# SSD decay path: exponent with per-partition bias on ScalarE, clamp fused with the CB mask multiply, and dt folded into the transposed x tiles

A Trainium2 kernel in Tile, reviewed for correctness before it was run.

## The reference

~~~python
import math
import jax, jax.numpy as jnp
from jax import lax
import numpy as np
D_MODEL = 1024
BATCH = 1
SEQ = 256
DEPTH = 2
ATT_HEAD_DIM = 64
ATT_HEADS = D_MODEL // ATT_HEAD_DIM
ATT_WIDTH = ATT_HEADS * ATT_HEAD_DIM
ROT_DIM = ATT_HEAD_DIM // 4
ROPE_THETA = 500000.0
MOBA_BLOCK = 256
MOBA_TOPK = 3
MOBA_Q_CHUNK = 16
SSM_EXPAND = 2
D_INNER = SSM_EXPAND * D_MODEL
SSM_HEAD_DIM = 64
SSM_HEADS = D_INNER // SSM_HEAD_DIM
SSM_GROUPS = 8
SSM_STATE = 128
SSM_CONV = 4
SSM_CHUNK = 256
XBC_DIM = D_INNER + 2 * SSM_GROUPS * SSM_STATE
D_FF = 4 * D_MODEL
ALPHA = (2 * DEPTH) ** 0.25
BETA = (8 * DEPTH) ** -0.25
LN_EPS = 1e-5
RMS_EPS = 1e-5
IN_SPLITS = (ATT_WIDTH, ATT_WIDTH, ATT_WIDTH, D_INNER, XBC_DIM, SSM_HEADS, D_MODEL, D_MODEL)
IN_WIDTH = sum(IN_SPLITS)
kernel_name = 'moba_ssd_gated_hybrid_deepnorm'
def _split(a, sizes):
    offsets = [int(o) for o in np.cumsum(sizes)[:-1]]
    return jnp.split(a, offsets, axis=-1)
def _pad_seq(t, s_pad):
    widths = [(0, 0)] * t.ndim
    widths[1] = (0, s_pad - t.shape[1])
    return jnp.pad(t, widths)
def layer_norm(x, g, b):
    xf = x.astype(jnp.float32)
    mu = xf.mean(-1, keepdims=True)
    var = jnp.square(xf - mu).mean(-1, keepdims=True)
    return ((xf - mu) * lax.rsqrt(var + LN_EPS) * g.astype(jnp.float32) + b.astype(jnp.float32)).astype(x.dtype)
def partial_rope(t, positions):
    half = ROT_DIM // 2
    inv_freq = ROPE_THETA ** (-jnp.arange(0, ROT_DIM, 2, dtype=jnp.float32) / ROT_DIM)
    ang = positions.astype(jnp.float32)[..., None] * inv_freq
    cos = jnp.cos(ang)[:, :, None, :]
    sin = jnp.sin(ang)[:, :, None, :]
    tf = t.astype(jnp.float32)
    x1, x2 = tf[..., :half], tf[..., half:ROT_DIM]
    out = jnp.concatenate([x1 * cos - x2 * sin, x2 * cos + x1 * sin, tf[..., ROT_DIM:]], axis=-1)
    return out.astype(t.dtype)
def moba_attention(q, k, v):
    bsz, nh, s, hd = q.shape
    nblk = -(-s // MOBA_BLOCK)
    s_pad = nblk * MOBA_BLOCK
    pad = ((0, 0), (0, 0), (0, s_pad - s), (0, 0))
    q, k, v = jnp.pad(q, pad), jnp.pad(k, pad), jnp.pad(v, pad)
    kb = k.reshape(bsz, nh, nblk, MOBA_BLOCK, hd)
    vb = v.reshape(bsz, nh, nblk, MOBA_BLOCK, hd)
    k_mean = kb.astype(jnp.float32).mean(axis=3)
    gate = jnp.einsum('bhsd,bhnd->bhsn', q.astype(jnp.float32), k_mean)
    q_blk = jnp.arange(s_pad) // MOBA_BLOCK
    past = jnp.arange(nblk)[None, :] < q_blk[:, None]
    gate = jnp.where(past, gate, -jnp.inf)
    topk = min(MOBA_TOPK, nblk)
    _, sel = lax.top_k(gate, topk)
    nq = s_pad // MOBA_Q_CHUNK
    q_c = jnp.moveaxis(q.reshape(bsz, nh, nq, MOBA_Q_CHUNK, hd), 2, 0)
    sel_c = jnp.moveaxis(sel.reshape(bsz, nh, nq, MOBA_Q_CHUNK, topk), 2, 0)
    bi = jnp.arange(bsz)[:, None, None, None]
    hi = jnp.arange(nh)[None, :, None, None]
    scale = hd ** -0.5
    n_sel = topk * MOBA_BLOCK
    def attend(args):
        ci, qc, selc = args
        qpos = ci * MOBA_Q_CHUNK + jnp.arange(MOBA_Q_CHUNK)
        own = (ci * MOBA_Q_CHUNK) // MOBA_BLOCK
        k_sel = kb[bi, hi, selc]
        v_sel = vb[bi, hi, selc]
        k_own = lax.dynamic_index_in_dim(kb, own, axis=2, keepdims=False)
        v_own = lax.dynamic_index_in_dim(vb, own, axis=2, keepdims=False)
        s_sel = jnp.einsum('bhqd,bhqtkd->bhqtk', qc, k_sel).reshape(bsz, nh, MOBA_Q_CHUNK, n_sel)
        s_own = jnp.einsum('bhqd,bhkd->bhqk', qc, k_own)
        valid_sel = jnp.arange(topk)[None, :] < (qpos // MOBA_BLOCK)[:, None]
        valid_sel = jnp.repeat(valid_sel, MOBA_BLOCK, axis=1)
        valid_own = (own * MOBA_BLOCK + jnp.arange(MOBA_BLOCK))[None, :] <= qpos[:, None]
        valid = jnp.concatenate([valid_sel, valid_own], axis=1)
        scores = jnp.concatenate([s_sel, s_own], axis=-1).astype(jnp.float32) * scale
        probs = jax.nn.softmax(jnp.where(valid, scores, -jnp.inf), axis=-1)
        p_sel = probs[..., :n_sel].reshape(bsz, nh, MOBA_Q_CHUNK, topk, MOBA_BLOCK).astype(v.dtype)
        p_own = probs[..., n_sel:].astype(v.dtype)
        return (jnp.einsum('bhqtk,bhqtkd->bhqd', p_sel, v_sel)
                + jnp.einsum('bhqk,bhkd->bhqd', p_own, v_own))
    out = lax.map(attend, (jnp.arange(nq), q_c, sel_c))
    out = jnp.moveaxis(out, 0, 2).reshape(bsz, nh, s_pad, hd)
    return out[:, :, :s]
def causal_dwconv(u, w, bias):
    kw = w.shape[0]
    out = lax.conv_general_dilated(
        u, w[:, None, :].astype(u.dtype), window_strides=(1,), padding=[(kw - 1, 0)],
        dimension_numbers=('NWC', 'WIO', 'NWC'), feature_group_count=u.shape[-1])
    return out + bias.astype(u.dtype)
def ssd_chunked(xs, dt, a, bm, cm):
    f32 = jnp.float32
    bsz, l, h, p = xs.shape
    g, n = bm.shape[2], bm.shape[3]
    hg = h // g
    q = SSM_CHUNK
    nc = l // q
    xdt = (xs.astype(f32) * dt[..., None]).reshape(bsz, nc, q, g, hg, p)
    a_dt = (dt * a).reshape(bsz, nc, q, g, hg).transpose(0, 1, 3, 4, 2)
    a_cs = jnp.cumsum(a_dt, axis=-1)
    bc = bm.astype(f32).reshape(bsz, nc, q, g, n)
    cc = cm.astype(f32).reshape(bsz, nc, q, g, n)
    causal = jnp.tril(jnp.ones((q, q), dtype=bool))
    seg = a_cs[..., :, None] - a_cs[..., None, :]
    decay = jnp.where(causal, jnp.exp(jnp.where(causal, seg, 0.0)), 0.0)
    cb = jnp.einsum('bclgn,bcsgn->bcgls', cc, bc)
    y_diag = jnp.einsum('bcgkls,bcsgkp->bclgkp', cb[:, :, :, None] * decay, xdt)
    decay_states = jnp.exp(a_cs[..., -1:] - a_cs)
    xw = xdt * decay_states.transpose(0, 1, 4, 2, 3)[..., None]
    states = jnp.einsum('bcsgn,bcsgkp->bcgkpn', bc, xw)
    chunk_decay = jnp.exp(a_cs[..., -1])
    def step(carry, inp):
        st, dec = inp
        return carry * dec[..., None, None] + st, carry
    init = jnp.zeros((bsz, g, hg, p, n), f32)
    _, prev = lax.scan(step, init, (jnp.moveaxis(states, 1, 0), jnp.moveaxis(chunk_decay, 1, 0)))
    prev = jnp.moveaxis(prev, 0, 1)
    y_off = (jnp.einsum('bclgn,bcgkpn->bclgkp', cc, prev)
             * jnp.exp(a_cs).transpose(0, 1, 4, 2, 3)[..., None])
    return (y_diag + y_off).reshape(bsz, l, h, p)
def gated_rmsnorm(y, z, w):
    hf = y.astype(jnp.float32) * jax.nn.silu(z.astype(jnp.float32))
    hgp = hf.reshape(*hf.shape[:-1], SSM_GROUPS, D_INNER // SSM_GROUPS)
    hgp = hgp * lax.rsqrt(jnp.mean(jnp.square(hgp), axis=-1, keepdims=True) + RMS_EPS)
    return hgp.reshape(hf.shape) * w.astype(jnp.float32)
def mamba2_branch(z, xbc, dt_raw, conv_w, conv_b, dt_bias, a_log, d_skip, ssm_norm_w):
    bsz, s, _ = xbc.shape
    xbc = jax.nn.silu(causal_dwconv(xbc, conv_w, conv_b))
    xs, bm, cm = _split(xbc, (D_INNER, SSM_GROUPS * SSM_STATE, SSM_GROUPS * SSM_STATE))
    dt = jax.nn.softplus(dt_raw.astype(jnp.float32) + dt_bias.astype(jnp.float32))
    a = -jnp.exp(a_log.astype(jnp.float32))
    s_pad = -(-s // SSM_CHUNK) * SSM_CHUNK
    xh = xs.reshape(bsz, s, SSM_HEADS, SSM_HEAD_DIM)
    y = ssd_chunked(_pad_seq(xh, s_pad), _pad_seq(dt, s_pad), a,
                    _pad_seq(bm.reshape(bsz, s, SSM_GROUPS, SSM_STATE), s_pad),
                    _pad_seq(cm.reshape(bsz, s, SSM_GROUPS, SSM_STATE), s_pad))[:, :s]
    y = y + xh.astype(jnp.float32) * d_skip.astype(jnp.float32)[:, None]
    return gated_rmsnorm(y.reshape(bsz, s, D_INNER), z, ssm_norm_w).astype(xbc.dtype)
def hybrid_mixer(x, positions, w_in, conv_w, conv_b, dt_bias, a_log, d_skip, ssm_norm_w,
                 w_attn_proj, w_ssm_proj, w_out):
    bsz, s, _ = x.shape
    q, k, v, z, xbc, dt_raw, g_att, g_ssm = _split(x @ w_in, IN_SPLITS)
    heads = (bsz, s, ATT_HEADS, ATT_HEAD_DIM)
    q = partial_rope(q.reshape(heads), positions).transpose(0, 2, 1, 3)
    k = partial_rope(k.reshape(heads), positions).transpose(0, 2, 1, 3)
    v = v.reshape(heads).transpose(0, 2, 1, 3)
    att = moba_attention(q, k, v).transpose(0, 2, 1, 3).reshape(bsz, s, ATT_WIDTH)
    y_ssm = mamba2_branch(z, xbc, dt_raw, conv_w, conv_b, dt_bias, a_log, d_skip, ssm_norm_w)
    merged = (jax.nn.sigmoid(g_att) * (att @ w_attn_proj)
              + jax.nn.sigmoid(g_ssm) * (y_ssm @ w_ssm_proj))
    return merged @ w_out
def squared_relu_mlp(h, w_up, w_down):
    return jnp.square(jax.nn.relu(h @ w_up)) @ w_down
def setup_inputs(seed: int = 0) -> dict:
    key = jax.random.key(seed)
    ks = jax.random.split(key, 20)
    f32 = jnp.float32
    def nrm(k, shape, scale):
        return jax.random.normal(k, shape, f32) * scale
    x = jax.random.normal(ks[0], (BATCH, SEQ, D_MODEL), f32)
    start = jax.random.randint(ks[1], (BATCH, 1), 0, 1024)
    positions = (start + jnp.arange(SEQ)[None, :]).astype(jnp.int32)
    ln1_g = 1.0 + nrm(ks[2], (DEPTH, D_MODEL), 0.02)
    ln1_b = nrm(ks[3], (DEPTH, D_MODEL), 0.02)
    w_in = nrm(ks[4], (DEPTH, D_MODEL, IN_WIDTH), D_MODEL ** -0.5)
    conv_w = nrm(ks[5], (DEPTH, SSM_CONV, XBC_DIM), SSM_CONV ** -0.5)
    conv_b = nrm(ks[6], (DEPTH, XBC_DIM), 0.01)
    u = jax.random.uniform(ks[7], (DEPTH, SSM_HEADS), f32)
    dt0 = jnp.exp(u * (math.log(0.1) - math.log(0.001)) + math.log(0.001))
    dt_bias = dt0 + jnp.log(-jnp.expm1(-dt0))
    a_log = jnp.log(jax.random.uniform(ks[8], (DEPTH, SSM_HEADS), f32, 1.0, 16.0))
    d_skip = 1.0 + nrm(ks[9], (DEPTH, SSM_HEADS), 0.1)
    ssm_norm_w = 1.0 + nrm(ks[10], (DEPTH, D_INNER), 0.02)
    w_attn_proj = nrm(ks[11], (DEPTH, ATT_WIDTH, D_MODEL), BETA * ATT_WIDTH ** -0.5)
    w_ssm_proj = nrm(ks[12], (DEPTH, D_INNER, D_MODEL), BETA * D_INNER ** -0.5)
    w_out = nrm(ks[13], (DEPTH, D_MODEL, D_MODEL), BETA * D_MODEL ** -0.5)
    ln2_g = 1.0 + nrm(ks[14], (DEPTH, D_MODEL), 0.02)
    ln2_b = nrm(ks[15], (DEPTH, D_MODEL), 0.02)
    w_up = nrm(ks[16], (DEPTH, D_MODEL, D_FF), D_MODEL ** -0.5)
    w_down = nrm(ks[17], (DEPTH, D_FF, D_MODEL), BETA * D_FF ** -0.5)
    return {'x': x, 'positions': positions, 'ln1_g': ln1_g, 'ln1_b': ln1_b, 'w_in': w_in,
            'conv_w': conv_w, 'conv_b': conv_b, 'dt_bias': dt_bias, 'a_log': a_log,
            'd_skip': d_skip, 'ssm_norm_w': ssm_norm_w, 'w_attn_proj': w_attn_proj,
            'w_ssm_proj': w_ssm_proj, 'w_out': w_out, 'ln2_g': ln2_g, 'ln2_b': ln2_b,
            'w_up': w_up, 'w_down': w_down}
def reference(x, positions, ln1_g, ln1_b, w_in, conv_w, conv_b, dt_bias, a_log, d_skip,
              ssm_norm_w, w_attn_proj, w_ssm_proj, w_out, ln2_g, ln2_b, w_up, w_down):
    for i in range(DEPTH):
        mix = hybrid_mixer(x, positions, w_in[i], conv_w[i], conv_b[i], dt_bias[i], a_log[i],
                           d_skip[i], ssm_norm_w[i], w_attn_proj[i], w_ssm_proj[i], w_out[i])
        x = layer_norm(ALPHA * x + mix, ln1_g[i], ln1_b[i])
        x = layer_norm(ALPHA * x + squared_relu_mlp(x, w_up[i], w_down[i]), ln2_g[i], ln2_b[i])
    return x
_drawn_inputs = setup_inputs
def setup_inputs(seed=0):
    import zlib
    import numpy as np
    out = dict(_drawn_inputs(seed))
    spreads = {}
    factors = {'conv_b': 8.0, 'd_skip': 5.714, 'ssm_norm_w': 22.735, 'w_attn_proj': 3.102}
    for name, (base, spread) in spreads.items():
        noise = np.random.default_rng([zlib.crc32(name.encode()), seed]).standard_normal(out[name].shape)
        drawn = base * np.exp(spread * noise) if base else spread * noise
        out[name] = __import__('jax').numpy.asarray(drawn.astype(out[name].dtype))
    for name, factor in factors.items():
        out[name] = (out[name] * factor).astype(out[name].dtype)
    return out
~~~

## The kernel before

This version passed the check below.

Parts that the change does not touch are left out, as marked.

~~~python
import math
from collections import defaultdict
from contextlib import ExitStack
import numpy as np
import concourse.bass as bass
import concourse.tile as tile
from concourse import mybir
from concourse._compat import with_exitstack
F32 = mybir.dt.float32
F32R = mybir.dt.float32r
I32 = mybir.dt.int32
AF = mybir.ActivationFunctionType
OP = mybir.AluOpType
D = 1024
S = 256
DEPTH = 2
ALPHA = float(np.float32((2 * DEPTH) ** 0.25))
EPS = 1e-5
NEG = -1.0e30
KD = D // 128
CHUNK = 512
NP = 32 * 5 + 16 + 16
HALVES = 185
HALF = 1024
KF = 32
SLOTS = 370
LATE = 79
U_BUFS = 31
Y_BUFS = 4
LOAD_AHEAD = 8
LOW_AHEAD = 4
START = -10
SS0, SS_STRIDE = 72, 6.75
SS_AT = tuple(int(SS0 + SS_STRIDE * (2 * g + 1)) + 6 for g in range(8))
AT_S = (98, 111, 118, 125, 132, 138, 145, 152)
AT_V = (111, 125, 132, 138, 145, 152, 159, 165)
# ... lines 37 to 51 left out
def trunk(ctx: ExitStack, tc: tile.TileContext, x, xT, pos, w, pch, hp, lnp, out):
    nc = tc.nc
    PSUM = bass.MemoryType.PSUM
    consts = ctx.enter_context(tc.tile_pool(name="consts", bufs=1))
    sb = ctx.enter_context(tc.tile_pool(name="sb", bufs=1))
    ps = ctx.enter_context(tc.tile_pool(name="ps", bufs=1, space=PSUM))
    dram = ctx.enter_context(tc.tile_pool(name="dram", bufs=1, space=bass.MemoryType.DRAM))
# ... lines 59 to 64 left out
    W = {}
# ... lines 66 to 74 left out
    def u_tile(name, dt=F32, shape=(128, 2, CHUNK)):
        return sb.tile(list(shape), dt, name=name, tag="u", bufs=U_BUFS)
    def new_acc(name):
        return ps.tile([128, CHUNK], F32, name=name, tag="acc", bufs=4)
    def new_yav(name):
        return ps.tile([128, CHUNK], F32, name=name, tag="yav", bufs=2)
    def new_tmp(name):
        return ps.tile([128, CHUNK], F32, name=name, tag="tmp", bufs=2)
    raws = {}
    def pieces(key):
        return (slice(0, 512), slice(512, HALF)) if key == (0, 0) else (slice(0, HALF),)
    def load_half(key):
        L, h = key
# ... lines 88 to 90 left out
    def high_half(key):
        L, h = key
        hi = u_tile(f"whi{L}_{h}", F32R, (128, HALF))
        for c in pieces(key):
            nc.scalar.copy(out=hi[:, c], in_=raws[key][:, c])
        W[key] = hi
    def low_half(key):
# ... lines 98 to 100 left out
        for c in pieces(key):
            nc.vector.tensor_tensor(out=lo[:, c], in0=raw[:, c], in1=W[key][:, c].bitcast(F32), op=OP.subtract)
        W[key] = (W[key], lo)
    def need(L, h, s, early=None):
        low = s - LOW_AHEAD if early is None else early
        lows[low].append((L, h))
        highs[low - 2].append((L, h))
        loads[low - 2 - LOAD_AHEAD].append((L, h))
    def mm3(o, xh, xl, wh, wl, first, last):
        nc.tensor.matmul(o, xh, wh, start=first, stop=False)
        nc.tensor.matmul(o, xh, wl, start=False, stop=False)
        nc.tensor.matmul(o, xl, wh, start=False, stop=last)
    def cols(base, L, h0, src, alloc, nk=KD, outer_from=None, quiet=False):
        g = {}
        outer_from = nk if outer_from is None else outer_from
        def one(t, k):
            if "o" not in g:
# ... lines 118 to 132 left out
        for t in range(2):
            for k in range(outer_from, nk, 2):
                if t == 0:
                    need(L, h0 + k // 2, s, base - 12 + k if quiet else None)
                slots[s] = (slot, [(t, k), (t, k + 1)])
                s += 1
# ... lines 139 to 169 left out
    ident = consts.tile([128, 128], F32, name="ident")
# ... lines 171 to 173 left out
    cmask = consts.tile([128, 384], F32, name="cmask")
    amask = consts.tile([128, 384], F32, name="amask")
    mhalf = consts.tile([128, 8], F32, name="mhalf")
    ones = consts.tile([128, 128], F32R, name="ones")
    def late_consts():
# ... lines 179 to 185 left out
        nc.gpsimd.memset(mhalf, -0.5)
        nc.vector.tensor_scalar(out=ones, in0=ident, scalar1=0.0, scalar2=1.0, op0=OP.mult, op1=OP.add)
    x_tok = consts.tile([128, 2, D], F32, name="x_tok")
    def new_x(name):
        return (sb.tile([128, KD, S], F32R, name=name + "h", tag="xh", bufs=1),
                sb.tile([128, KD, S], F32R, name=name + "l", tag="xl", bufs=1))
    X = {}
# ... lines 193 to 198 left out
    def split_x(j, a=0, b=2):
        k = slice(2 * j + a, 2 * j + b)
        hi = X[0][0][:, k, :]
        nc.scalar.copy(out=hi, in_=xraw[j][:, a:b])
        nc.vector.tensor_tensor(out=X[0][1][:, k, :], in0=xraw[j][:, a:b], in1=hi.bitcast(F32), op=OP.subtract)
    def load_x_tok():
        nc.gpsimd.dma_start(out=x_tok, in_=x.rearrange("(t p) d -> p t d", p=128))
    cos2 = consts.tile([128, 2, 16], F32, name="cos2")
    sin2 = consts.tile([128, 2, 16], F32, name="sin2")
    R = {}
    def rope_load():
        R["posi"] = consts.tile([128, 2], I32, name="posi")
        nc.gpsimd.dma_start(out=R["posi"], in_=pos)
        R["invf"] = consts.tile([128, 8], F32, name="invf")
        for j in range(8):
            nc.gpsimd.memset(R["invf"][:, j:j + 1], float(np.float32(500000.0 ** (-2.0 * j / 16.0))))
        for n in ("ang", "nrev"):
            R[n] = consts.tile([128, 2, 8], F32, name=n)
    def rope_angles():
        posf = consts.tile([128, 2], F32, name="posf")
        ang, nrev, MAGIC = R["ang"], R["nrev"], 12582912.0
        nc.vector.tensor_copy(posf, R["posi"])
        for t in range(2):
            nc.vector.tensor_scalar(out=ang[:, t, :], in0=R["invf"], scalar1=posf[:, t:t + 1], scalar2=None,
                                    op0=OP.mult)
        nc.vector.tensor_scalar(out=nrev, in0=ang, scalar1=1.0 / (2.0 * math.pi), scalar2=MAGIC,
                                op0=OP.mult, op1=OP.add)
        nc.vector.tensor_scalar(out=nrev, in0=nrev, scalar1=MAGIC, scalar2=None, op0=OP.subtract)
    def rope_reduce(a, b):
        ang, nrev = R["ang"], R["nrev"]
        for p in _two_pi_pieces(8, 6)[a:b]:
            nc.vector.scalar_tensor_tensor(out=ang, in0=nrev, scalar=-p, in1=ang, op0=OP.mult, op1=OP.add)
    def rope_sin():
        ang = R["ang"]
        nc.vector.tensor_scalar(out=ang, in0=ang, scalar1=3.1415925, scalar2=-3.1415925, op0=OP.min, op1=OP.max)
        nc.scalar.activation(sin2[:, :, 8:16], ang, AF.Sin)
    def rope_cos():
        ang, nrev = R["ang"], R["nrev"]
        nc.vector.tensor_scalar(out=sin2[:, :, 0:8], in0=sin2[:, :, 8:16], scalar1=-1.0, scalar2=None, op0=OP.mult)
        nc.vector.scalar_tensor_tensor(out=nrev, in0=ang, scalar=-1.0, in1=ang, op0=OP.mult, op1=OP.min)
        nc.vector.tensor_scalar(out=nrev, in0=nrev, scalar1=math.pi / 2, scalar2=None, op0=OP.add)
        for h in range(2):
            nc.scalar.activation(cos2[:, :, 8 * h:8 * h + 8], nrev, AF.Sin)
    def split_psum(s, hi, lo, src):
        nc.scalar.copy(out=hi, in_=src)
        if s is None:
            nc.vector.tensor_tensor(out=lo, in0=src, in1=hi.bitcast(F32), op=OP.subtract)
            return
        at(s, lambda: nc.vector.tensor_tensor(out=lo, in0=src, in1=hi.bitcast(F32), op=OP.subtract))
    def new_T(name):
        return (u_tile(name + "h", F32R, (128, 4, S)), u_tile(name + "l", F32R, (128, 4, S)))
    def transpose_half(s, dst, src, t, j, name):
        tp = new_tmp(name).rearrange("p (k s) -> p k s", k=4)
        for k in range(4):
            nc.tensor.transpose(tp[:, k, :], src[:, k * 128:k * 128 + 128], ident)
        split_psum(s, dst[0][:, j:j + 4, t * 128:t * 128 + 128], dst[1][:, j:j + 4, t * 128:t * 128 + 128], tp)
    def transpose_pair(src, c, name):
        tp = new_tmp(name).rearrange("p (k s) -> p k s", k=2)
        for k in range(2):
            for t in range(2):
                nc.tensor.transpose(tp[:, k, t * 128:t * 128 + 128],
                                    src[:, t, c + k * 128:c + k * 128 + 128], ident)
        return tp
    def rstd_of(dst, src, n):
        nc.gpsimd.tensor_tensor(out=dst, in0=src, in1=mhalf[:, 0:n], op=OP.pow)
    class Norm:
# ... lines 265 to 267 left out
        def part(self, t, n, bn=True):
            if n == 0:
                self.st[t] = sb.tile([128, 2, 6], F32, name=f"{self.name}st{t}", tag="st", bufs=3)
                self.mv[t] = sb.tile([128, 4], F32, name=f"{self.name}mv{t}", tag="mv", bufs=3)
            xs = x_tok[:, t, n * CHUNK:n * CHUNK + CHUNK]
            nc.vector.scalar_tensor_tensor(out=xs, in0=xs, scalar=ALPHA, in1=self.mix(n, t),
                                           op0=OP.mult, op1=OP.add)
            if bn:
                self.bn(t, n)
        def bn(self, t, n):
            nc.vector.bn_stats(out=self.st[t][:, n, :], in_=x_tok[:, t, n * CHUNK:n * CHUNK + CHUNK])
        def stats(self, t):
            mv = self.mv[t]
            nc.vector.bn_aggr(out=mv[:, 0:2], in_=self.st[t])
            nc.vector.tensor_scalar(out=mv[:, 2:3], in0=mv[:, 1:2], scalar1=EPS, scalar2=None, op0=OP.add)
            rstd_of(mv[:, 3:4], mv[:, 2:3], 1)
        def scale(self, t, ns=(0, 1)):
            mv, gb = self.mv[t], self.gb()
            for n in ns:
                xs = x_tok[:, t, n * CHUNK:n * CHUNK + CHUNK]
                nc.vector.scalar_tensor_tensor(out=xs, in0=xs, scalar=mv[:, 0:1], in1=gb[n][:, 0, :],
                                               op0=OP.subtract, op1=OP.mult)
                nc.vector.scalar_tensor_tensor(out=xs, in0=xs, scalar=mv[:, 3:4], in1=gb[n][:, 1, :],
                                               op0=OP.mult, op1=OP.add)
                if self.final:
                    eng = nc.sync if n == 0 else nc.scalar
                    eng.dma_start(out=out[t * 128:t * 128 + 128, n * CHUNK:n * CHUNK + CHUNK], in_=xs)
        def turn(self, t, n):
            transpose_half(None, X[self.xn], x_tok[:, t, n * CHUNK:n * CHUNK + CHUNK], t, 4 * n,
                           f"{self.name}x{t}{n}")
    def load_ln(dst, L, which):
# ... lines 299 to 304 left out
    def plan_layer(L):
        B = L * SLOTS
        P = {}
        def load_params():
            P["pc"] = sb.tile([128, NP], F32, name=f"pc{L}", tag="pc", bufs=2)
            nc.gpsimd.dma_start(out=P["pc"], in_=pch[L])
            P["hp"] = sb.tile([128, 2, 32], F32, name=f"hpt{L}", tag="hpt", bufs=2)
# ... lines 312 to 315 left out
        xsrc = lambda k: (X[2 * L][0], X[2 * L][1], k)
        def gemm_ct(o, h, half, src=None, k0=None, nh=1):
            wh, wl = W[L, h]
            src = src or xsrc
            k0 = 4 * half if k0 is None else k0
            for i in range(4):
                k, c = k0 + i, (4 * half + i) * 128
# ... lines 323 to 331 left out
        def dt_evac():
            P["dtc"] = sb.tile([32, S], F32, name=f"dtc{L}", tag="csT", bufs=2)
            nc.scalar.copy(out=P["dtc"], in_=P["dtp"][0:32, 0:S])
        def dt_tok():
            dtp = new_tmp(f"dtt{L}")
            for t in range(2):
                nc.tensor.transpose(dtp[:, t * 32:t * 32 + 32], P["dtc"][:, t * 128:t * 128 + 128],
                                    ident[0:32, 0:32])
            P["dtp"] = dtp
        def dt_softplus():
            hpt, dtp = P["hp"], P["dtp"]
            aneg = sb.tile([128, 32], F32, name=f"aneg{L}", tag="aneg", bufs=1)
            dt = sb.tile([128, 2, 32], F32, name=f"dt{L}", tag="dt", bufs=2)
            dw = sb.tile([128, 4, 64], F32, name=f"dw{L}", tag="dw", bufs=1)
            P["dt"] = dt
            dt2 = dt.rearrange("p t h -> p (t h)")
            nc.vector.tensor_tensor(out=dt, in0=dtp[:, 0:64].rearrange("p (t h) -> p t h", t=2),
                                    in1=hpt[:, 0, :].unsqueeze(1).to_broadcast([128, 2, 32]), op=OP.add)
            nc.vector.scalar_tensor_tensor(out=dw[:, 0, :], in0=dt2, scalar=-1.0, in1=dt2, op0=OP.mult, op1=OP.min)
            nc.scalar.activation(aneg, hpt[:, 1, :], AF.Exp)
            nc.scalar.activation(dw[:, 0, :], dw[:, 0, :], AF.Exp)
            nc.vector.tensor_scalar(out=aneg, in0=aneg, scalar1=-1.0, scalar2=None, op0=OP.mult)
            nc.vector.tensor_scalar(out=dw[:, 1, :], in0=dw[:, 0, :], scalar1=2.0, scalar2=None, op0=OP.add)
            nc.vector.reciprocal(out=dw[:, 1, :], in_=dw[:, 1, :])
            nc.vector.tensor_tensor(out=dw[:, 1, :], in0=dw[:, 0, :], in1=dw[:, 1, :], op=OP.mult)
            nc.vector.tensor_tensor(out=dw[:, 2, :], in0=dw[:, 1, :], in1=dw[:, 1, :], op=OP.mult)
            nc.vector.tensor_scalar(out=dw[:, 3, :], in0=dw[:, 2, :], scalar1=2.0 / 15.0, scalar2=None, op0=OP.mult)
            for j in (13, 11, 9, 7, 5, 3):
                nc.vector.scalar_tensor_tensor(out=dw[:, 3, :], in0=dw[:, 3, :], scalar=2.0 / j, in1=dw[:, 2, :],
                                               op0=OP.add, op1=OP.mult)
            nc.vector.scalar_tensor_tensor(out=dw[:, 3, :], in0=dw[:, 3, :], scalar=2.0, in1=dw[:, 1, :],
                                           op0=OP.add, op1=OP.mult)
            nc.vector.scalar_tensor_tensor(out=dt2, in0=dt2, scalar=0.0, in1=dw[:, 3, :], op0=OP.max, op1=OP.add)
            adt = sb.tile([128, 2, 32], F32, name=f"adt{L}", tag="adt", bufs=1)
            P["adt"] = adt
            nc.vector.tensor_tensor(out=adt, in0=dt, in1=aneg.unsqueeze(1).to_broadcast([128, 2, 32]), op=OP.mult)
        def dt_sums():
            adt = P["adt"]
            csp = new_tmp(f"csp{L}")
            nc.tensor.matmul(csp[0:32, 0:256], adt[:, 0, :], cmask[:, 0:256], start=True, stop=False)
            nc.tensor.matmul(csp[0:32, 128:256], adt[:, 1, :], cmask[:, 0:128], start=False, stop=True)
            csT = sb.tile([32, S], F32, name=f"csT{L}", tag="csT", bufs=2)
            nc.scalar.copy(out=csT, in_=csp[0:32, 0:256])
            P["csT"] = csT
            P["csd"] = dram.tile([32, S], F32, name=f"csd{L}", tag="csd", bufs=2)
            nc.sync.dma_start(out=P["csd"], in_=csT)
        def dt_turn():
            ctp = new_tmp(f"ctp{L}")
            for t in range(2):
                nc.tensor.transpose(ctp[:, t * 32:t * 32 + 32], P["csT"][:, t * 128:t * 128 + 128],
                                    ident[0:32, 0:32])
            cst = sb.tile([128, 2, 32], F32, name=f"cst{L}", tag="cst", bufs=2)
            nc.vector.tensor_copy(cst.rearrange("p t h -> p (t h)"), ctp[:, 0:64])
            P["cst"] = cst
        need(L, 4, B + 8)
        for half in range(2):
            slots[B + 8 + half] = (dt_slot, half)
        at(B + 10, dt_evac)
        at(B + 12, dt_tok)
        at(B + 12, dt_softplus)
        at(B + 17, dt_sums)
        at(B + 27, dt_turn)
        busy.update(B + i for i in (12, 17, 27))
        XB = B + 10
        cacc, c4s = {}, {}
        def conv_slot(i, half):
            if half == 0:
                cacc[i] = new_acc(f"acc_x{L}_{i}")
            gemm_ct(cacc[i][:, 0:S], 5 + i, half)
        def conv_taps(i, first):
            if i % 4 == 0 and first:
                c4s[i // 4] = u_tile(f"cv{L}_{i // 4}", shape=(128, 4, S))
            pc, c, o = P["pc"], c4s[i // 4][:, i % 4, :], cacc[i][:, 0:S]
            q = i * 5
            if first:
                nc.scalar.activation(c, o, AF.Identity, scale=pc[:, q + 3:q + 4], bias=pc[:, q + 4:q + 5])
                return
            for j in range(3):
                d = 3 - j
                nc.vector.scalar_tensor_tensor(out=c[:, d:S], in0=o[:, 0:S - d], scalar=pc[:, q + j:q + j + 1],
                                               in1=c[:, d:S], op0=OP.mult, op1=OP.add)
        def conv_silu(b):
            nc.scalar.activation(c4s[b], c4s[b], AF.Silu)
        xs_t, cbm = {}, {}
        def xs_turn(b, t):
            if t == 0:
                xs_t[b] = u_tile(f"xs{L}{b}")
            tp = new_tmp(f"xtp{L}{b}{t}")
            for i in range(4):
                nc.tensor.transpose(tp[:, i * 128:i * 128 + 128], c4s[b][:, i, t * 128:t * 128 + 128], ident)
            nc.scalar.copy(out=xs_t[b][:, t, :], in_=tp)
        def cb_make(g):
            c4 = c4s[4 + g // 2]
            bt, ct = c4[:, 2 * (g % 2), :], c4[:, 2 * (g % 2) + 1, :]
            cp = new_tmp(f"cbp{L}{g}")
            nc.tensor.matmul(cp[:, 0:256], bt[:, 0:128], ct, start=True, stop=True)
            nc.tensor.matmul(cp[:, 256:384], bt[:, 128:256], ct[:, 128:256], start=True, stop=True)
            cbm[g] = sb.tile([128, 384], F32, name=f"cb{L}{g}", tag="cb", bufs=8)
            nc.vector.tensor_tensor(out=cbm[g], in0=cp[:, 0:384], in1=cmask, op=OP.mult)
        for i in range(32):
            need(L, 5 + i, XB + 2 * i)
            for half in range(2):
                slots[XB + 2 * i + half] = (conv_slot, i, half)
            at(XB + 2 * i + 2, conv_taps, i, True)
            at(XB + 2 * i + 3, conv_taps, i, False)
        for b in range(8):
            r = XB + 8 * b + 8
            at(r + 2, conv_silu, b)
            for j in range(2):
                if b < 4:
                    at(res(r + 7 + j), xs_turn, b, j)
                else:
                    at(res(r + 5 + j), cb_make, 2 * (b - 4) + j)
        T = {}
        def qk_evac(which, c, f):
            tk = T[which + "s", c] = u_tile(f"{which}s{L}{c}")
            for t in range(2):
                nc.scalar.copy(out=tk[:, t, :], in_=f.tile[t])
        def qk_rope(which, c):
            tk = T[which + "s", c]
            rt = sb.tile([128, 2, 8, 16], F32, name=f"{which}r{L}{c}", tag="rope", bufs=1)
            t4 = tk.rearrange("p t (h d) -> p t h d", h=8)
            for o in range(2):
                nc.vector.tensor_tensor(
                    out=rt[:, :, :, 8 * o:8 * o + 8], in0=t4[:, :, :, 8 - 8 * o:16 - 8 * o],
                    in1=sin2[:, :, 8 * o:8 * o + 8].unsqueeze(2).to_broadcast([128, 2, 8, 8]), op=OP.mult)
            a = t4[:, :, :, 0:16]
            nc.vector.tensor_tensor(out=a, in0=a, in1=cos2.unsqueeze(2).to_broadcast([128, 2, 8, 16]), op=OP.mult)
            nc.vector.tensor_tensor(out=a, in0=a, in1=rt, op=OP.add)
        def qk_turn(which, c, j):
            if j == 0:
                T[which, c] = u_tile(f"{which}T{L}{c}", shape=(128, 4, S))
            tp = transpose_pair(T[which + "s", c], 256 * j, f"{which}tp{L}{c}{j}")
            eng = nc.scalar.copy if j == 0 else nc.vector.tensor_copy
            eng(out=T[which, c][:, 2 * j:2 * j + 2, :], in_=tp)
        def v_evac(c, f):
            T["v", c] = u_tile(f"v{L}{c}")
            for t in range(2):
                nc.scalar.copy(out=T["v", c][:, t, :], in_=f.tile[t])
        for c in range(2):
            for i, which in enumerate("qkv"):
# ... lines 473 to 475 left out
                cols(base, L, 37 + 4 * (j - 1) if j else 0, xsrc, f,
                     outer_from=0 if (j == 0 and L) else None, quiet=True)
                if which == "v":
                    at(base + 8, v_evac, c, f)
# ... lines 480 to 504 left out
        for d, name, base, h0, n, func in ((zs, "z", B + 114, 57, 4, AF.Silu), (ga, "ga", B + 146, 73, 2, AF.Sigmoid),
                                           (gs, "gs", B + 162, 81, 2, AF.Sigmoid)):
            for b in range(n):
                banks = [ct_bank(base, h0, 4 * b + 2 * j, 4 * b + 2 * j + 2, name, None) for j in range(2)]
                at(base + 8 * b + 8, act_evac, d, b, banks, func, name)
        G = {}
# ... lines 511 to 520 left out
        def at_mask(h, sp):
            e = sb.tile([128, 384], F32, name=f"pe{L}_{h}", tag="e15", bufs=4)
            nm = sb.tile([128, 6], F32, name=f"nm{L}_{h}", tag="nm", bufs=3)
            for t, (a, b) in enumerate(((0, 128), (128, 384))):
                nc.vector.tensor_tensor_reduce(out=e[:, a:b], in0=sp[:, a:b], in1=amask[:, a:b], scale=-0.125,
                                               scalar=3.0e38, op0=OP.add, op1=OP.min, accum_out=nm[:, t:t + 1])
            G["e", h], G["nm", h] = e, nm
        def at_exp(h):
            e, nm = G["e", h], G["nm", h]
            for t, (a, b) in enumerate(((0, 128), (128, 384))):
                nc.scalar.activation(e[:, a:b], e[:, a:b], AF.Exp, scale=-1.0, bias=nm[:, t:t + 1],
                                     accum_out=nm[:, 2 + t:3 + t])
        def at_norm(h):
            e, nm = G["e", h], G.pop(("nm", h))
            nc.vector.reciprocal(out=nm[:, 4:6], in_=nm[:, 2:4])
            for t, (a, b) in enumerate(((0, 128), (128, 384))):
                nc.vector.tensor_scalar(out=e[:, a:b], in0=e[:, a:b], scalar1=nm[:, 4 + t:5 + t], scalar2=None,
                                        op0=OP.mult)
        def at_turn(h):
            e = G.pop(("e", h))
            tp = new_tmp(f"pt{L}_{h}")
            for i in range(3):
                nc.tensor.transpose(tp[:, i * 128:i * 128 + 128], e[:, i * 128:i * 128 + 128], ident)
            pt = sb.tile([128, 384], F32, name=f"pts{L}_{h}", tag="pt", bufs=2)
            nc.scalar.copy(out=pt, in_=tp[:, 0:384])
            G["pt", h] = pt
        def at_av(p):
            g = p // 2
            if p % 2 == 0:
                G["av", g] = new_yav(f"av{L}{g}").rearrange("p (k s) -> p k s", k=2)
            av = G["av", g][:, p % 2, :]
            for t, (a, b) in enumerate(((0, 256), (256, 384))):
                for i in range(2):
                    h = 2 * p + i
                    hs = slice((h % 8) * 64, (h % 8) * 64 + 64)
                    nc.tensor.matmul(av[64 * i:64 * i + 64, 128 * t:256], T["v", h // 8][:, t, hs],
                                     G["pt", h][:, a:b], start=(t == 0), stop=(t == 1))
            for i in range(2):
                G.pop(("pt", 2 * p + i))
        def at_out(s, g):
            if g % 2 == 0:
                attT[g // 2] = new_T(f"attT{L}{g // 2}")
            r = slice(2 * (g % 2), 2 * (g % 2) + 2)
            split_psum(s, attT[g // 2][0][:, r, :], attT[g // 2][1][:, r, :], G.pop(("av", g)))
        def at_pair(p):
            s = B + AT_S[p]
            at(s, at_scores, p)
            for i in range(2):
                at(s + 1 + i, at_exp, 2 * p + i)
                at(s + 2 + i, at_norm, 2 * p + i)
            v = B + AT_V[p]
            r = v - 5
            for i in range(2):
                r = res(r)
                at(r, at_turn, 2 * p + i)
                r += 1
            assert r < v
            at(v, at_av, p)
            if p % 2 == 1:
                at(v + 1, at_out, v + 1, p // 2)
        E = {}
        yT = {}
        def ss_load(p):
            E["pb", p] = sb.tile([128, 2, S], F32, name=f"pb{L}_{p}", tag="pb", bufs=2)
            nc.sync.dma_start(out=E["pb", p].rearrange("p i s -> p (i s)"),
                              in_=P["csd"][2 * p:2 * p + 2, :].rearrange("h s -> (h s)").partition_broadcast(128))
        def ss_seg(p):
            pb = E.pop(("pb", p))
            e = sb.tile([128, 2, 384], F32, name=f"ev{L}_{p}", tag="e3", bufs=3)
            cst = P["cst"]
            for i in range(2):
                h = 2 * p + i
                for t in range(2):
                    nc.vector.tensor_scalar(out=e[:, i, 256 * t:256 + 128 * t], in0=pb[:, i, 128 * t:256],
                                            scalar1=cst[:, t, h:h + 1], scalar2=0.0,
                                            op0=OP.subtract, op1=OP.min)
            E[p] = e
        def ss_exp(p):
            nc.scalar.activation(E[p], E[p], AF.Exp)
        def ss_mask(p):
            e, dt, cb = E[p], P["dt"], cbm[p // 2]
            for i in range(2):
                h = 2 * p + i
                for t in range(2):
                    r = slice(256 * t, 256 + 128 * t)
                    nc.vector.scalar_tensor_tensor(out=e[:, i, r], in0=e[:, i, r], scalar=dt[:, t, h:h + 1],
                                                   in1=cb[:, r], op0=OP.mult, op1=OP.mult)
        def ss_y(p):
            g = p // 2
            if p % 2 == 0:
                E["yp", g] = new_yav(f"yp{L}{g}").rearrange("p (k s) -> p k s", k=2)
            yp, e, xt = E["yp", g][:, p % 2, :], E.pop(p), xs_t[p // 4]
            for t in range(2):
                for i in range(2):
                    hs = slice((2 * (p % 4) + i) * 64, (2 * (p % 4) + i) * 64 + 64)
                    nc.tensor.matmul(yp[64 * i:64 * i + 64, 128 * t:256], xt[:, t, hs],
                                     e[:, i, 256 * t:256 + 128 * t], start=(t == 0), stop=(t == 1))
        def ss_sum(g):
            y = sb.tile([128, 2, S], F32, name=f"y{L}{g}", tag="y", bufs=Y_BUFS)
            yp = E.pop(("yp", g))
            for k in range(2):
                ct = 2 * g + k
                nc.vector.scalar_tensor_tensor(out=y[:, k, :], in0=c4s[ct // 4][:, ct % 4, :],
                                               scalar=P["pc"][:, 176 + ct:177 + ct], in1=yp[:, k, :],
                                               op0=OP.mult, op1=OP.add)
            E["y", g] = y
        def ss_gate(g):
            y = E["y", g]
            k = 2 * (g % 2)
            nc.vector.tensor_tensor(out=y, in0=y, in1=zs[g // 2][:, k:k + 2, :], op=OP.mult)
        def ss_square(g):
            E["sq", g] = sb.tile([128, 2, S], F32, name=f"sq{L}{g}", tag="sq", bufs=1)
            nc.scalar.activation(E["sq", g], E["y", g], AF.Square)
        def ss_add(g):
            sq = E["sq", g]
            nc.vector.tensor_tensor(out=sq[:, 0, :], in0=sq[:, 0, :], in1=sq[:, 1, :], op=OP.add)
        def ss_sq_high(g):
            E["sh", g] = sb.tile([128, 2, S], F32R, name=f"sh{L}{g}", tag="sh", bufs=1)
            nc.scalar.copy(out=E["sh", g][:, 0, :], in_=E["sq", g][:, 0, :])
        def ss_sq_low(g):
            sh = E["sh", g]
            nc.vector.tensor_tensor(out=sh[:, 1, :], in0=E.pop(("sq", g))[:, 0, :], in1=sh[:, 0, :].bitcast(F32),
                                    op=OP.subtract)
        def ss_mean(g):
            tp = new_tmp(f"sqp{L}{g}")
            sh = E.pop(("sh", g))
            for j in range(2):
                nc.tensor.matmul(tp[:, 0:S], ones, sh[:, j, :], start=(j == 0), stop=(j == 1))
            r = sb.tile([128, S], F32, name=f"rs{L}{g}", tag="rs", bufs=1)
            rc = sb.tile([128, 8], F32, name=f"rc{L}{g}", tag="rc", bufs=2)
            nc.vector.transpose(r, tp[:, 0:S])
            nc.vector.tensor_scalar(out=rc, in0=r.rearrange("p (b r) -> p b r", b=8)[:, :, 0],
                                    scalar1=1.0 / 256.0, scalar2=EPS, op0=OP.mult, op1=OP.add)
            rstd_of(rc, rc, 8)
            E["rs", g], E["rc", g] = r, rc
        def ss_rstd(g):
            nc.vector.transpose(E["rs", g].rearrange("p (b r) -> p b r", b=8),
                                E.pop(("rc", g)).unsqueeze(2).to_broadcast([128, 8, 32]))
        def ss_scale(g):
            y, r = E["y", g], E.pop(("rs", g))
            for k in range(2):
                ct = 2 * g + k
                nc.vector.scalar_tensor_tensor(out=y[:, k, :], in0=y[:, k, :],
                                               scalar=P["pc"][:, 160 + ct:161 + ct], in1=r,
                                               op0=OP.mult, op1=OP.mult)
        def ss_high(g):
            if g % 2 == 0:
                yT[g // 2] = new_T(f"yT{L}{g // 2}")
            k = 2 * (g % 2)
            nc.scalar.copy(out=yT[g // 2][0][:, k:k + 2, :], in_=E["y", g])
        def ss_low(g):
            k = 2 * (g % 2)
            hi, lo = (a[:, k:k + 2, :] for a in yT[g // 2])
            nc.vector.tensor_tensor(out=lo, in0=E.pop(("y", g)), in1=hi.bitcast(F32), op=OP.subtract)
        free = 0
        for g in range(8):
            v = B + SS_AT[g]
            for p in (2 * g, 2 * g + 1):
                s = int(B + SS0 + SS_STRIDE * p)
                at(s - 10, ss_load, p)
                at(s - 1, ss_seg, p)
                at(s + 2, ss_exp, p)
                at(s + 3, ss_mask, p)
                at(v, ss_y, p)
            at(v + 1, ss_sum, g)
            s = free = max(v + 2, B + 114 + 8 * (g // 2) + 10, free + 7)
            for i, step in ((-1, ss_gate), (1, ss_square), (2, ss_add), (3, ss_sq_high), (5, ss_sq_low)):
                at(s + i, step, g)
            s = res(s + 8)
            at(s, ss_mean, g)
            at(s + 2, ss_rstd, g)
            at(s + 2, ss_scale, g)
            at(s + 3, ss_high, g)
            at(s + 5, ss_low, g)
        for p in range(8):
            at_pair(p)
        mT, mb = {}, {}
        gb1, gb2 = [], []
        def ap_evac(c, g):
            a = ga[c // 4][:, c % 4:c % 4 + 2, :].rearrange("p k s -> p (k s)")
            nc.vector.tensor_tensor(out=a, in0=g["o"], in1=a, op=OP.mult)
        for c in range(0, 8, 2):
            g = ct_bank(B + 178, 89, c, c + 2, "ap", lambda k: (*attT[k // 4], k % 4))
            at(B + 178 + 2 * c + 5, ap_evac, c, g)
        def merge(c, g):
            m = gs[c // 4][:, c % 4, :]
            nc.vector.tensor_tensor(out=m, in0=g["o"][:, 0:S], in1=m, op=OP.mult)
            nc.vector.tensor_tensor(out=m, in0=m, in1=ga[c // 4][:, c % 4, :], op=OP.add)
        def merge_high(c):
            if c % 4 == 0:
                mT[c // 4] = new_T(f"mT{L}{c // 4}")
            nc.scalar.copy(out=mT[c // 4][0][:, c % 4, :], in_=gs[c // 4][:, c % 4, :])
        def merge_low(c):
            hi, lo = (a[:, c % 4, :] for a in mT[c // 4])
            nc.vector.tensor_tensor(out=lo, in0=gs[c // 4][:, c % 4, :], in1=hi.bitcast(F32), op=OP.subtract)
        for c in range(8):
            g = ct_bank(B + 194, 97, c, c + 1, "sp", lambda k: (*yT[k // 4], k % 4), nh=2)
            r = B + 194 + 4 * c + 4
            at(r, merge, c, g)
            at(r + (c < 7), merge_high, c)
            at(r + (c < 7), merge_low, c)
        at(B + 202, load_ln, gb1, L, 0)
        fo = []
        for n in range(2):
            f = acc_pair(f"acc_o{L}{n}")
            fo.append(f)
            cols(B + 226 + 8 * n, L, 113 + 4 * n, lambda k: (*mT[k // 4], k % 4), f, outer_from=0)
        nm1 = Norm(f"la{L}", lambda n, t: fo[n].tile[t], lambda: gb1, 2 * L + 1, False)
        def new_x_at(i):
            X[i] = new_x(f"x{i}")
        at(B + 230, new_x_at, 2 * L + 1)
        at(B + 231, nm1.part, 0, 0)
# ... lines 733 to 743 left out
        M = B + 242
# ... lines 745 to 750 left out
        def up_square(c, t):
            r = hr[c][:, t, :]
            nc.vector.tensor_tensor(out=r, in0=r, in1=r, op=OP.mult)
        def up_turn(s, t):
            if t == 0:
# ... lines 756 to 769 left out
        def up_high(c, j):
            if j == 0:
                hT[c] = new_T(f"hT{L}{c}")
            nc.scalar.copy(out=hT[c][0][:, 2 * j:2 * j + 2, :], in_=hr[c][:, j, :].rearrange("p (k s) -> p k s", k=2))
        def up_low(c, j):
            nc.vector.tensor_tensor(out=hT[c][1][:, 2 * j:2 * j + 2, :],
                                    in0=hr[c][:, j, :].rearrange("p (k s) -> p k s", k=2),
                                    in1=hT[c][0][:, 2 * j:2 * j + 2, :].bitcast(F32), op=OP.subtract)
        for c in range(1, 8):
            base = M + 8 + 16 * (c - 1)
# ... lines 780 to 877 left out
def _layout(inputs):
    f = {k: np.asarray(v) for k, v in inputs.items()}
    halves, pch, hp, lnp = [], [], [], []
    X = 5120
# ... lines 882 to 884 left out
    for L in range(DEPTH):
# ... lines 886 to 903 left out
        halves.append(down[28:32])
        cw = np.concatenate([f["conv_w"][L], f["conv_b"][L][None]], axis=0).T
        cp = np.stack([cw[o:o + 128] for o in order], axis=1).reshape(128, 160)
        pch.append(np.concatenate([cp, f["ssm_norm_w"][L].reshape(16, 128).T,
# ... lines 908 to 920 left out
def kernel(**inputs):
# ... lines 922 to 925 left out
    for name, a in _layout(inputs).items():
        a = np.ascontiguousarray(a)
        arrays[f"in_{name}_dram"] = a
        args.append(nc.dram_tensor(f"in_{name}_dram", a.shape, mybir.dt.from_np(a.dtype), kind="ExternalInput").ap())
    args.append(nc.dram_tensor("out_0_dram", (S, D), F32, kind="ExternalOutput").ap())
# ... lines 931 to 935 left out
~~~

## The change

The change takes work off VectorE in the state-space branch. The decay is computed directly on ScalarE as an exponential of the broadcast cumulative sum with the negated per-token sum as bias, so the separate subtract step goes away. The clamp that covers the non-causal positions becomes a minimum with 1, fused with the multiply by the masked C·B tile, in one instruction per head pair. The factor dt is applied once, when the transposed x tiles leave PSUM, instead of once per decay tile.

~~~diff
--- before.py
+++ after.py
@@ -380,10 +380,11 @@
             for t in range(2):
                 nc.tensor.transpose(ctp[:, t * 32:t * 32 + 32], P["csT"][:, t * 128:t * 128 + 128],
                                     ident[0:32, 0:32])
             cst = sb.tile([128, 2, 32], F32, name=f"cst{L}", tag="cst", bufs=2)
-            nc.vector.tensor_copy(cst.rearrange("p t h -> p (t h)"), ctp[:, 0:64])
-            P["cst"] = cst
+            nc.vector.tensor_scalar(out=cst.rearrange("p t h -> p (t h)"), in0=ctp[:, 0:64], scalar1=-1.0,
+                                    scalar2=None, op0=OP.mult)
+            P["ncst"] = cst
         need(L, 4, B + 8)
         for half in range(2):
             slots[B + 8 + half] = (dt_slot, half)
         at(B + 10, dt_evac)
@@ -418,9 +419,12 @@
                 xs_t[b] = u_tile(f"xs{L}{b}")
             tp = new_tmp(f"xtp{L}{b}{t}")
             for i in range(4):
                 nc.tensor.transpose(tp[:, i * 128:i * 128 + 128], c4s[b][:, i, t * 128:t * 128 + 128], ident)
-            nc.scalar.copy(out=xs_t[b][:, t, :], in_=tp)
+            nc.vector.tensor_tensor(out=xs_t[b][:, t, :].rearrange("p (h d) -> p h d", h=8),
+                                    in0=tp.rearrange("p (h d) -> p h d", h=8),
+                                    in1=P["dt"][:, t, 8 * b:8 * b + 8].unsqueeze(2).to_broadcast([128, 8, 64]),
+                                    op=OP.mult)
         def cb_make(g):
             c4 = c4s[4 + g // 2]
             bt, ct = c4[:, 2 * (g % 2), :], c4[:, 2 * (g % 2) + 1, :]
             cp = new_tmp(f"cbp{L}{g}")
@@ -583,29 +587,19 @@
         def ss_load(p):
             E["pb", p] = sb.tile([128, 2, S], F32, name=f"pb{L}_{p}", tag="pb", bufs=2)
             nc.sync.dma_start(out=E["pb", p].rearrange("p i s -> p (i s)"),
                               in_=P["csd"][2 * p:2 * p + 2, :].rearrange("h s -> (h s)").partition_broadcast(128))
-        def ss_seg(p):
+        def ss_exp(p):
             pb = E.pop(("pb", p))
-            e = sb.tile([128, 2, 384], F32, name=f"ev{L}_{p}", tag="e3", bufs=3)
-            cst = P["cst"]
+            e = E[p] = sb.tile([128, 2, 384], F32, name=f"ev{L}_{p}", tag="e3", bufs=3)
             for i in range(2):
-                h = 2 * p + i
                 for t in range(2):
-                    nc.vector.tensor_scalar(out=e[:, i, 256 * t:256 + 128 * t], in0=pb[:, i, 128 * t:256],
-                                            scalar1=cst[:, t, h:h + 1], scalar2=0.0,
-                                            op0=OP.subtract, op1=OP.min)
-            E[p] = e
-        def ss_exp(p):
-            nc.scalar.activation(E[p], E[p], AF.Exp)
+                    nc.scalar.activation(e[:, i, 256 * t:256 + 128 * t], pb[:, i, 128 * t:256], AF.Exp,
+                                         bias=P["ncst"][:, t, 2 * p + i:2 * p + i + 1])
         def ss_mask(p):
-            e, dt, cb = E[p], P["dt"], cbm[p // 2]
-            for i in range(2):
-                h = 2 * p + i
-                for t in range(2):
-                    r = slice(256 * t, 256 + 128 * t)
-                    nc.vector.scalar_tensor_tensor(out=e[:, i, r], in0=e[:, i, r], scalar=dt[:, t, h:h + 1],
-                                                   in1=cb[:, r], op0=OP.mult, op1=OP.mult)
+            nc.vector.scalar_tensor_tensor(out=E[p], in0=E[p], scalar=1.0,
+                                           in1=cbm[p // 2].unsqueeze(1).to_broadcast([128, 2, 384]),
+                                           op0=OP.min, op1=OP.mult)
         def ss_y(p):
             g = p // 2
             if p % 2 == 0:
                 E["yp", g] = new_yav(f"yp{L}{g}").rearrange("p (k s) -> p k s", k=2)
@@ -677,10 +671,9 @@
             v = B + SS_AT[g]
             for p in (2 * g, 2 * g + 1):
                 s = int(B + SS0 + SS_STRIDE * p)
                 at(s - 10, ss_load, p)
-                at(s - 1, ss_seg, p)
-                at(s + 2, ss_exp, p)
+                at(s + 1, ss_exp, p)
                 at(s + 3, ss_mask, p)
                 at(v, ss_y, p)
             at(v + 1, ss_sum, g)
             s = free = max(v + 2, B + 114 + 8 * (g // 2) + 10, free + 7)
~~~

## The check

The check is the build for the chip, then a run in the instruction-level simulator with its race detector on. The run must end, and the outputs must be finite and agree with the reference within bounds. The ways it can end:

A. it passes
B. a data race: two accesses to the same memory (SBUF, PSUM or DRAM) that nothing orders, a PSUM bank conflict among them
C. a semaphore race: a wait that different increments can meet, or an increment or clear that is not ordered with a wait and can change what the wait sees
D. deadlock or hang: instructions wait on each other for ever, whether the build finds the cycle, the simulator stops, or the run times out
E. NaN or inf turns up in an output or on the way
F. wrong values: finite, but they differ from the reference by more than the check allows
G. a read of memory that was never written or still holds another tile's data, or an access out of bounds
H. the build refuses the kernel: no space, an operand or instruction that the hardware rules do not allow, or a check of the builder such as low-precision accumulation
I. the chip stops the program with an error

## The review, before the run

**Decay algebra and range (least trusted).** Before, `ss_seg` computed `min(pb - cst, 0)` and only then took Exp, so every result lay in [0, 1]. Now `ss_exp` runs `AF.Exp` on `pb` with `bias=P["ncst"]`, and the clamp comes afterwards, as `op0=OP.min` with `scalar=1.0`.

Partition s and column l hold a_cs[l] − a_cs[s]. The slices `e[:, i, 0:256]` and `e[:, i, 256:384]` each contain a full 128×128 diagonal block, including l < s. There the exponent is positive, because a_cs decreases. At l=0, s=127 it is the sum of dt·|a| over 127 tokens.

- Inputs: dt_raw is about N(0,1), dt0 is log-uniform in [0.001, 0.1], and |a| is uniform in [1, 16].
- Mean dt is about 1.6·dt0, so a strong head (dt0 near 0.1, |a| near 16) decays by about 2.4 per token, or about 300 per block.
- fp32 exp overflows above 88.7, which needs dt0·|a| above roughly 0.43.
- Averaged over the two distributions, about 13% of heads qualify. That is about four of 32 per layer, so an overflow in 64 heads is almost certain.

`E[p]` therefore receives +inf in the non-causal triangle. Arithmetically the next instruction repairs it: min(inf, 1) = 1, then 1 × 0 from `cbm` is 0. Final outputs would be finite and right. But inf is written to SBUF and read back, so a finiteness check on instruction results stops the run at `ss_exp`. The old order never made an inf. Elsewhere the kernel uses `NEG = -1.0e30` and `scalar=3.0e38` rather than infinities.

**dt folding.** `xs_turn` multiplies by `P["dt"][:, t, 8*b:8*b+8]`. `ss_y` reads `xs_t[p // 4]` at head offset `2*(p%4)+i`, so column block j of `xs_t[b]` is head 8b+j. Token tile t and the partitions match the old `dt[:, t, h:h+1]`. The skip term in `ss_sum` reads `c4s`, not `xs_t`, so it is not scaled by dt. Safe.

**Order of production.** `dt_softplus` is placed at B+12 and the first `xs_turn` no earlier than B+25. `dt_turn` is at B+27 and the first `ss_exp` at B+73. Safe.

**Sign.** `ncst` is `ctp * -1.0`, and the activation computes in + bias, which is pb − cst. Safe. No shown reader of `P["cst"]` remains.

**Slots.** `pb` has two buffers. `ss_load(p+2)` comes at least at s_p+3, after `ss_exp(p)` at s_p+1. `e3` has three; a pair lives from s+1 to v, about s+12, and the next group's first tile begins near s+14. At most two are needed in program order. No slot cycle.

**Coverage.** The four activations write columns 0:256 and 256:384 for both i, all 768 elements, before the whole-tile `ss_mask`. Nothing unwritten is read.

**PSUM.** `xs_turn` now evacuates `tmp` on VectorE, with one PSUM operand and one SBUF broadcast. Tile orders the transposes, the read and the bank reuse. The PSUM skill page allows one PSUM tensor input on VectorE. Safe.

**Shapes and operands.** `cbm[...].unsqueeze(1).to_broadcast([128, 2, 384])` follows the pattern already used in `dt_softplus`, and the [128, 8, 64] broadcast that of `ss_rstd`. The bias is a [128, 1] fp32 slice, as in `at_exp`. Safe.

**In-place and synchronization.** `ss_mask` reads and writes `E[p]` over the identical access pattern. No manual semaphores are added, and ACT to DVE to PE order comes from tile tracking.

**Numerics.** Moving dt from the decay to x only changes rounding. The min with 1 bounds slightly positive exponents as the old clamp did.

Everything else closes. The open point is whether the transient infinity is tolerated.

A 0.27, B 0.01, C 0.01, D 0.02, E 0.62, F 0.03, G 0.01, H 0.03, I 0.00

Forecast: E

## The result

The version produced NaN or inf.

~~~text
NonfiniteError: dt.float32@pb0_15_3407_set+256:[[512, 128], [1, 256]]_acted has 2071 nonfinite elements, 6.3201904296875%
~~~

## The repair

A later version passed the same check. Against the failing version:

~~~diff
--- before.py
+++ after.py
@@ -582,29 +582,30 @@
             at(v, at_av, p)
             if p % 2 == 1:
                 at(v + 1, at_out, v + 1, p // 2)
         E = {}
         yT = {}
         def ss_load(p):
             E["pb", p] = sb.tile([128, 2, S], F32, name=f"pb{L}_{p}", tag="pb", bufs=2)
             nc.sync.dma_start(out=E["pb", p].rearrange("p i s -> p (i s)"),
                               in_=P["csd"][2 * p:2 * p + 2, :].rearrange("h s -> (h s)").partition_broadcast(128))
-        def ss_exp(p):
+        def ss_seg(p):
             pb = E.pop(("pb", p))
             e = E[p] = sb.tile([128, 2, 384], F32, name=f"ev{L}_{p}", tag="e3", bufs=3)
             for i in range(2):
                 for t in range(2):
-                    nc.scalar.activation(e[:, i, 256 * t:256 + 128 * t], pb[:, i, 128 * t:256], AF.Exp,
+                    nc.scalar.activation(e[:, i, 256 * t:256 + 128 * t], pb[:, i, 128 * t:256], AF.Abs,
                                          bias=P["ncst"][:, t, 2 * p + i:2 * p + i + 1])
+        def ss_exp(p):
+            nc.scalar.activation(E[p], E[p], AF.Exp, scale=-1.0)
         def ss_mask(p):
-            nc.vector.scalar_tensor_tensor(out=E[p], in0=E[p], scalar=1.0,
-                                           in1=cbm[p // 2].unsqueeze(1).to_broadcast([128, 2, 384]),
-                                           op0=OP.min, op1=OP.mult)
+            nc.vector.tensor_tensor(out=E[p], in0=E[p], in1=cbm[p // 2].unsqueeze(1).to_broadcast([128, 2, 384]),
+                                    op=OP.mult)
         def ss_y(p):
             g = p // 2
             if p % 2 == 0:
                 E["yp", g] = new_yav(f"yp{L}{g}").rearrange("p (k s) -> p k s", k=2)
             yp, e, xt = E["yp", g][:, p % 2, :], E.pop(p), xs_t[p // 4]
             for t in range(2):
                 for i in range(2):
                     hs = slice((2 * (p % 4) + i) * 64, (2 * (p % 4) + i) * 64 + 64)
                     nc.tensor.matmul(yp[64 * i:64 * i + 64, 128 * t:256], xt[:, t, hs],
@@ -666,18 +667,19 @@
             k = 2 * (g % 2)
             hi, lo = (a[:, k:k + 2, :] for a in yT[g // 2])
             nc.vector.tensor_tensor(out=lo, in0=E.pop(("y", g)), in1=hi.bitcast(F32), op=OP.subtract)
         free = 0
         for g in range(8):
             v = B + SS_AT[g]
             for p in (2 * g, 2 * g + 1):
                 s = int(B + SS0 + SS_STRIDE * p)
                 at(s - 10, ss_load, p)
+                at(s + 1, ss_seg, p)
                 at(s + 1, ss_exp, p)
                 at(s + 3, ss_mask, p)
                 at(v, ss_y, p)
             at(v + 1, ss_sum, g)
             s = free = max(v + 2, B + 114 + 8 * (g // 2) + 10, free + 7)
             for i, step in ((-1, ss_gate), (1, ss_square), (2, ss_add), (3, ss_sq_high), (5, ss_sq_low)):
                 at(s + i, step, g)
             s = res(s + 8)
             at(s, ss_mean, g)
~~~

## Why

The failing lines are in `ss_exp`. It calls `nc.scalar.activation(e[:, i, 256 * t:256 + 128 * t], pb[:, i, 128 * t:256], AF.Exp, bias=P["ncst"]...)`, which computes exp(pb − cst) with no bound on the argument. The bound comes only afterwards, in `ss_mask`, as `scalar=1.0` with `op0=OP.min`. In the version before, `ss_seg` applied `op0=OP.subtract, op1=OP.min` with `scalar2=0.0`, and Exp ran on the result, so nothing could exceed 1.

The message fits one of these calls. The tile name `pb0_15` comes from `name=f"pb{L}_{p}"` with L = 0 and p = 15. The suffix `+256:[[512, 128], [1, 256]]` is 128 partitions of 256 columns starting at element 256, which is `pb[:, 1, 0:256]`. That is i = 1, t = 0, head 2·15 + 1 = 31. The operand holds 128 × 256 = 32768 elements, and 2071 / 32768 is the printed 6.3201904296875%.

Partition s and column l hold a_cs[l] − a_cs[s]. The sums fall with position, so the argument is positive where l < s. That region is a triangle of 128·127/2 = 8128 elements in the first 128 columns.

fp32 exp overflows above about 88.7. If each token decayed equally, pairs at least 64 tokens apart would number 64·65/2 = 2080, close to 2071. That means about 1.4 of exponent per token, below the 2.4 or so that the strongest heads can reach.

The repair splits the step. `ss_seg` now runs `AF.Abs` with the same bias, giving |pb − cst|, and `ss_exp` runs `nc.scalar.activation(E[p], E[p], AF.Exp, scale=-1.0)`. In the causal region the difference is ≤ 0 up to rounding, so exp(−|x|) equals exp(x). In the other triangle the value is at most 1, and the mask in `cbm` still brings it to zero. No infinity is formed, so this removes the overflow itself and does not merely hide it from the check.

Its `at(s + 1, ss_seg, p)` only schedules the new step. The change of `ss_mask` to a plain multiply follows from it: the minimum with 1 has become redundant. Keeping the minimum should pass too (not run).

The repair leaves the dt multiply in `xs_turn`, the negation into `P["ncst"]` and the broadcast of `cbm` as they were. That version passed, so those parts of the change are cleared. It also shows that `pb` and the bias were finite, since Abs would have carried an infinity through.

The evidence does not settle whether heads of layer 1 would overflow too, because the run stopped before them. It does not give the final outputs that the failing version would have produced without the check either. By arithmetic, min(inf, 1) × 0 is 0, so they would probably have been right (not run).

## On a chip

Probably only the checker objects: the code takes the minimum with 1 and then multiplies by the zero mask, so a +inf or a huge finite value ends as 0. This rests on the code and arithmetic; the ScalarE skill page gives exp's result for an infinite input but not for a finite input that overflows, and a NaN in that place would not be safe to assume away.

## The review in hindsight

The forecast was E, and the review named the cause and the place. The deciding step was to compare the order of clamp and exponent: "The old order never made an inf." It then put numbers on the non-causal triangle instead of stopping at the fact that the mask multiplies it by zero. It also predicted that a finiteness check on instruction results "stops the run at `ss_exp`", which is where the message arose.

One estimate remains unconfirmed. The review expected overflow in "about four of 32 per layer", while the message names a single head, 31 of layer 0, in the last pair of that layer. If the pairs ran in order and every earlier result was checked, none of the first 31 heads of that layer overflowed, so the rate for these inputs may be lower than 13%. The weaker claim, that some head overflows, was enough and held.

The 0.27 left on passing covered whether a passing infinity is tolerated; the run shows that it is not.

## What to carry to other kernels

When a clamp is moved from before an exponential to after it, bound the argument over every element the instruction computes, including those a later mask sets to zero. The check here rejects a nonfinite intermediate result even when the next instruction would discard it. For a causal decay whose exponents are at most 0 on the causal side (check this first), exp(−|x|) keeps the causal values up to rounding and bounds the rest by 1, as the repair did; the mask is still needed to zero the rest.
